# A change to a kernel

A Trainium2 kernel in Tile for eight cores. Each change is traced through the code before it is run; then its result is given, and at the end why.

## The inputs

From the reference program:

~~~python
D_MODEL = 1024
BATCH = 1
SEQ = 2048
DEPTH = 1
D_RNN = D_MODEL
H_R = 16
DH_R = D_RNN // H_R
RG_C = 8.0
CONV_W = 4
D_M = D_MODEL
H_M = 4
DH_M = D_M // H_M
CHUNK = 128
IN_SIZES = [D_RNN, D_RNN, D_M, D_M, D_M, H_M, H_M, D_MODEL, D_MODEL]
D_IN = sum(IN_SIZES)
EPS = 1e-6
kernel_name = "hybrid_rglru_mlstm_gated_block"
_drawn_inputs = setup_float32
def setup_float32(seed: int = 0) -> dict:
    key = jax.random.key(0)
    ks = jax.random.split(key, 24)
    L = DEPTH
    nrm = lambda k, shape, scale: jax.random.normal(k, shape, jnp.float32) * scale
    u = jax.random.uniform(ks[9], (L, D_RNN), jnp.float32, minval=0.9, maxval=0.999)
    s = u ** (1.0 / RG_C)
    rg_lambda = jnp.log(s) - jnp.log1p(-s)
    ml_b_f = jnp.broadcast_to(jnp.linspace(3.0, 6.0, H_M, dtype=jnp.float32), (L, H_M)) + nrm(ks[16], (L, H_M), 0.01)
    return {
        "x": nrm(ks[0], (BATCH, SEQ, D_MODEL), 1.0),
        "g_pre": 1.0 + nrm(ks[1], (L, D_MODEL), 0.05),
        "w_in": nrm(ks[2], (L, D_MODEL, D_IN), D_MODEL ** -0.5),
        "rg_conv_w": nrm(ks[3], (L, CONV_W, D_RNN), CONV_W ** -0.5),
        "rg_conv_b": nrm(ks[4], (L, D_RNN), 0.02),
        "rg_w_a": nrm(ks[5], (L, H_R, DH_R, DH_R), DH_R ** -0.5),
        "rg_b_a": nrm(ks[6], (L, D_RNN), 0.02),
        "rg_w_x": nrm(ks[7], (L, H_R, DH_R, DH_R), DH_R ** -0.5),
        "rg_b_x": nrm(ks[8], (L, D_RNN), 0.02),
        "rg_lambda": rg_lambda,
        "ml_conv_w": nrm(ks[10], (L, CONV_W, D_M), CONV_W ** -0.5),
        "ml_conv_b": nrm(ks[11], (L, D_M), 0.02),
        "ml_w_q": nrm(ks[12], (L, H_M, DH_M, DH_M), DH_M ** -0.5),
        "ml_w_k": nrm(ks[13], (L, H_M, DH_M, DH_M), DH_M ** -0.5),
        "ml_w_v": nrm(ks[14], (L, H_M, DH_M, DH_M), DH_M ** -0.5),
        "ml_b_i": nrm(ks[15], (L, H_M), 0.1),
        "ml_b_f": ml_b_f,
        "ml_norm_g": 1.0 + nrm(ks[17], (L, D_M), 0.05),
        "ml_skip": 1.0 + nrm(ks[18], (L, D_M), 0.05),
        "w_branch_r": nrm(ks[19], (L, D_RNN, D_MODEL), D_RNN ** -0.5),
        "w_branch_m": nrm(ks[20], (L, D_M, D_MODEL), D_M ** -0.5),
        "w_out": nrm(ks[21], (L, D_MODEL, D_MODEL), D_MODEL ** -0.5),
        "g_post": 1.0 + nrm(ks[22], (L, D_MODEL), 0.05),
    }
def setup_float32(seed=0):
    import zlib
    import numpy as np
    out = dict(_drawn_inputs(seed))
    spreads = {}
    factors = {'rg_b_a': 54.384,
     'rg_b_x': 48.522,
     'ml_conv_b': 3.142,
     'ml_b_i': 64.0,
     'ml_skip': 3.763,
     'ml_norm_g': 4.118}
    for name, (base, spread) in spreads.items():
        noise = np.random.default_rng([zlib.crc32(name.encode()), seed]).standard_normal(out[name].shape)
        drawn = base * np.exp(spread * noise) if base else spread * noise
        out[name] = __import__('jax').numpy.asarray(drawn.astype(out[name].dtype))
    for name, factor in factors.items():
        out[name] = (out[name] * factor).astype(out[name].dtype)
    return out
def setup_inputs():
    return {k: jnp.asarray(v).astype(jnp.bfloat16) for k, v in setup_float32(0).items()}
~~~

## The kernel

This version passes the check below. Lines that stand in the diff are not repeated here, as marked.

~~~python
# ... lines 1 to 4 stand in the diff
def input_shard_spec():
    vec = (None, HEADS)
    return {
        "rg_conv_w": (None, None, HEADS),
        "rg_conv_b": vec,
        "rg_w_a": (None, HEADS, None, None),
        "rg_b_a": vec,
        "rg_w_x": (None, HEADS, None, None),
        "rg_b_x": vec,
        "rg_lambda": vec,
        "ml_conv_w": (None, None, HEADS),
        "ml_conv_b": vec,
        "ml_w_q": (None, HEADS, None, None),
        "ml_w_k": (None, HEADS, None, None),
        "ml_w_v": (None, HEADS, None, None),
        "ml_norm_g": vec,
        "ml_skip": vec,
    }
EPS = 1e-6
G8 = [list(range(8))]
def kernel(tc, ins, outs):
    nc = tc.nc
    bf, f32 = mybir.dt.bfloat16, mybir.dt.float32
    ACT = mybir.ActivationFunctionType
    OP = mybir.AluOpType
    AX = mybir.AxisListType
    out = outs[0]
    pid = nc.partition_id()
    half = pid // 4
    head = pid % 4
    eye = np.eye(128, dtype=np.float32)
    tri = np.triu(np.ones((128, 128), np.float32))
    cons_np = np.concatenate([eye, tri, np.ones((128, 128), np.float32)], axis=1)
    fl = np.zeros((8, 128, 8), np.float32)
    for r in range(8):
# ... lines 40 to 94 stand in the diff
            nc.sync.dma_start(out=w_qkv[n][:], in_=ins[n][0, 0, :, :].rearrange("(k p) e -> p k e", p=128))
# ... lines 96 to 156 stand in the diff
                nc.vector.tensor_scalar(xs[:n, :], src, rs[:n, :], scale_extra, OP.mult, OP.mult)
            tp = pt.tile([128, 8, 128], bf, name="tp", tag="tr")
# ... lines 159 to 168 stand in the diff
                nc.tensor.matmul(p[:], lhsT=w[:, k, mt * 128:(mt + 1) * 128], rhs=xT[:, k, nh * 512:(nh + 1) * 512], start=(k == 0), stop=(k == 7))
            return p
        def proj_halo(w, dst):
            for mt in range(2):
# ... lines 173 to 214 stand in the diff
        nc.scalar.activation(lab[:], lab[:], ACT.Exp, scale=-1.0)
        lln = wk.tile([128, 10], f32, name="lln", tag="lln", bufs=1)
        nc.scalar.activation(lln[:], lab[:], ACT.Ln, bias=1.0)
        nc.vector.tensor_scalar(lf[:], lf[:], 0.0, None, OP.min)
        nc.vector.tensor_tensor(lf[:], lf[:], lln[:], OP.subtract)
        s4 = T([128, 3, 2], f32, "s4")
        for j, m in enumerate((4.0, 8.0, -4.0)):
            nc.vector.tensor_scalar(s4[:, j, :], lf[:, 8:10], m, None, OP.mult)
        fp = mmps()
        nc.tensor.matmul(fp[:, 0:8], lhsT=tri_f, rhs=lf[:, 0:8], start=True, stop=True)
        nc.tensor.matmul(fp[:, 8:16], lhsT=ones_f, rhs=lf[:, 0:8], start=True, stop=True)
        fs = T([128, 16], f32, "fs")
        nc.vector.tensor_copy(fs[:], fp[:, 0:16])
        cum = T([128, 8], f32, "cum")
        nc.vector.tensor_tensor_scan(cum[:], fs[:, 8:16], nbig[:].to_broadcast([128, 8]), 0.0, OP.add, OP.max)
        F = T([128, 8], f32, "F")
        nc.vector.tensor_tensor(F[:], cum[:], fs[:, 8:16], OP.subtract)
# ... lines 232 to 242 stand in the diff
        nc.vector.tensor_tensor(sc[:, 0:1], cum[:, 7:8], L[:, 1023:1024], OP.add)
        nc.vector.tensor_scalar(sc[:, 1:2], L[:, 1023:1024], 0.0, cum[:, 7:8], OP.max, OP.add)
        scr = T([128, 8, 2], f32, "scr")
        with tc.collective(replica_groups=G8, shared_outs=[scr[:]], sems=1) as cc:
            n = cc.remote_dma_broadcast_einops(scr[:], sc[:], remote_sem=cc.sems[0], repeat="R p f -> S p R f")
            cc.wait_inc(cc.sems[0], n, acquire=[scr[:]])
        wg = T([128, 8], f32, "wg")
        nc.vector.tensor_tensor(wg[:], g[:], Lend[:], OP.subtract)
        nc.scalar.activation(wg[:], wg[:], ACT.Exp, bias=l64[:])
# ... lines 252 to 259 stand in the diff
                p = mmps()
                for wi in range(4):
                    nc.tensor.matmul(p[:], lhsT=dg_m[:, mt, wi, :], rhs=mx[:, mt, nh * 512 + wi:nh * 512 + wi + 512], start=(wi == 0), stop=False)
                nc.tensor.matmul(p[:], lhsT=cbr[:, mt * 128:(mt + 1) * 128], rhs=onesr[:], start=False, stop=True)
                th = wk.tile([128, 512], bf, name="thc", tag="thc")
                nc.scalar.activation(th[:], p[:], ACT.Tanh, scale=0.5)
                nc.vector.scalar_tensor_tensor(c2[:, mt, nh * 512:(nh + 1) * 512], th[:], 1.0, p[:], OP.add, OP.mult)
        rx = proj_conv_in(w_rx, "rx")
        rg2 = T([128, 4, 2, 1024], bf, "rg2", "b16b")
        u, iu, hs = rg2[:, 0], rg2[:, 1], rg2[:, 2]
        y_r = rg2[:, 3].rearrange("p m (s j) -> p (m s j)", j=128).rearrange("p (s m j) -> p s m j", s=8, m=2)
        rg1 = T([128, 4, 2, 1024], bf, "rg1", "b16c")
        aa = rg1[:, 0:2].rearrange("p a m j -> p (a m j)").bitcast(f32).rearrange("p (m j) -> p m j", m=2)
        b2, sz_r = rg1[:, 2], rg1[:, 3]
        for nh in range(2):
            for mt in range(2):
# ... lines 276 to 287 stand in the diff
            for k in range(2):
# ... lines 289 to 331 stand in the diff
            n = cc.remote_dma_broadcast_einops(hrv[:], hend[:], remote_sem=cc.sems[0], repeat="R p f -> S p R f")
            cc.wait_inc(cc.sems[0], n, acquire=[hrv[:]])
        def zgate(w, s):
            for nh in range(2):
                for mt in range(2):
                    p = proj(w, nh, mt)
                    th = wk.tile([128, 512], bf, name="thz", tag="thc")
# ... lines 339 to 359 stand in the diff
        enm = T([128, 8], f32, "enm")
        nc.vector.tensor_scalar(enm[:], lt[:, 0:8], sin[:, 1:2], None, OP.max)
        nc.vector.tensor_tensor(enm[:], enm[:], F[:], OP.add)
        nc.scalar.activation(enm[:], enm[:], ACT.Exp, scale=-1.0)
        nc.vector.tensor_scalar(L[:], L[:], sin[:, 1:2], None, OP.max)
        M = L
# ... lines 366 to 379 stand in the diff
        q2 = T([128, 2, 1024], bf, "q2")
        for nh in range(2):
            sl = slice(nh * 512, (nh + 1) * 512)
            for mt in range(2):
                p = mmps()
                for k in range(2):
                    nc.tensor.matmul(p[:], lhsT=w_qkv["ml_w_k"][:, k, mt * 128:(mt + 1) * 128], rhs=c2[:, k, sl], start=(k == 0), stop=(k == 1))
                nc.scalar.mul(kT[:, mt, sl], p[:], 1.0 / 64)
                p = mmps()
                for k in range(2):
                    nc.tensor.matmul(p[:], lhsT=w_qkv["ml_w_q"][:, k, mt * 128:(mt + 1) * 128], rhs=c2[:, k, sl], start=(k == 0), stop=(k == 1))
# ... lines 391 to 396 stand in the diff
        rd = T([128, 8], f32, "rd")
        y_m = T([128, 8, 2, 128], bf, "y_m", "c2")
# ... lines 399 to 406 stand in the diff
            p = mmps()
            for cc_ in range(4):
                c = hf * 4 + cc_
                cs = slice(c * 128, (c + 1) * 128)
# ... lines 411 to 416 stand in the diff
                p = mmps()
                nc.tensor.matmul(p[:, 0:257], lhsT=PT[:, c, :], rhs=va[:, c, :], start=True, stop=False)
                if c:
                    for d in range(2):
# ... lines 421 to 430 stand in the diff
            hsl = slice(hf * 4, hf * 4 + 4)
            nc.vector.reciprocal(rd[:, hsl], rd[:, hsl])
            rstd = wk.tile([128, 4], f32, name="rstd", tag="rstd")
            nc.vector.tensor_tensor(rstd[:], rd[:, hsl], rd[:, hsl], OP.mult)
            nc.vector.tensor_tensor(rstd[:], rstd[:], mv[:, hsl, 1], OP.mult)
            nc.vector.tensor_scalar(rstd[:], rstd[:], 4.0 * EPS, None, OP.add)
            nc.gpsimd.tensor_tensor(rstd[:], rstd[:], mhalf[:], OP.pow)
            nc.vector.tensor_tensor(rstd[:], rstd[:], rd[:, hsl], OP.mult)
# ... lines 439 to 479 stand in the diff
            for e in range(2):
                for d in range(8):
                    nc.tensor.matmul(pq[e][:], lhsT=yT[:, d, t * 128:(t + 1) * 128], rhs=w_out[:, d, e * 512:(e + 1) * 512], start=(d == 0), stop=(d == 7))
                jk = wk.tile([128, 512], bf, name="jk", tag="t512")
# ... lines 484 to 498 stand in the diff
~~~

## The check

Each version is built for the chip and then run in the instruction-level simulator with its race detector on. The run must end, and the outputs must be finite and agree with the reference within bounds. A version can fail by a data race, a semaphore race, a deadlock, NaN or inf, wrong values, a read of memory that it has not written, or a refusal by the build. The simulator fills memory that was never written with NaN and refuses most reads of bytes that still belong to an earlier tile. Tile gives a tile its slot at its first write; tiles of one tag take their slots in the order in which the code first writes them, while other ready work may be reordered; a deadlock over slots is found when the kernel is built. The race detector takes semaphore waits and drains, with what follows from them, as order. Queue order serves between TensorE's matmuls and transposes, except in the row-tile case below; on another engine it does not order a compute instruction's write after an earlier compute instruction's read, whatever the distance. It also counts as data races, when nothing orders them, two engines on one PSUM bank and 32-partition quadrant, reads included; two matmuls from different row tiles of one tiling mode into one bank and quadrant; and two Pool instructions in which different Q7 cores both read or both write the same 16 partitions, the cores being counted from each operand's start partition. A wait on an engine's compute instruction covers its earlier compute instructions. Most reads of SBUF or PSUM bytes last written under another tensor's name are refused, padding included.

## Change 1, to the kernel above

~~~diff
--- before.py
+++ after.py
@@ -1,4 +1,6 @@
+import contextlib
 import math
+import ml_dtypes
 import numpy as np
 from concourse import bass, mybir
 HEADS = ("core_b", "hbm")
@@ -40,55 +42,65 @@
         fl[r, :, 0] = r // 4
         fl[r, :, 1 + r % 4] = 1.0
     cons_d = nc.inline_tensor(cons_np, name="cons_tab")
+    consb_d = nc.inline_tensor(np.concatenate([eye, tri], axis=1).astype(ml_dtypes.bfloat16), name="consb_tab")
     flag_d = nc.inline_tensor(fl.reshape(8 * 128, 8), name="flag_tab")
     x = ins["x"]
     w_in = ins["w_in"]
     def wseg(off, n):
         return w_in[0, :, bass.ds(off, n)].rearrange("(k p) c -> p k c", p=128)
-    import contextlib
     with contextlib.ExitStack() as es:
         P = es.enter_context(tc.sbuf_pool(name="per", bufs=1))
         wk = es.enter_context(tc.sbuf_pool(name="wk", bufs=2))
         ps = es.enter_context(tc.psum_pool(name="ps", bufs=4))
+        pf = es.enter_context(tc.psum_pool(name="pf", bufs=2))
         pt = es.enter_context(tc.psum_pool(name="pt", bufs=2))
-        pst = es.enter_context(tc.psum_pool(name="pst", bufs=1))
         def T(shape, dt, name, tag=None):
             return P.tile(shape, dt, name=name, tag=tag or name)
         def mmps(name="mm"):
             return ps.tile([128, 512], f32, name=name, tag="mm")
-        xts = []
-        for i in range(8):
-            xt = wk.tile([128, 1024], bf, name="xt", tag="xt", bufs=3)
-            nc.sync.dma_start(out=xt[:], in_=x[0, bass.ds(half * 1024 + i * 128, 128), :])
-            xts.append(xt)
-            if i == 0:
-                cons = T([128, 384], f32, "cons")
-                nc.sync.dma_start(out=cons[:], in_=cons_d[:, :])
-                flag = T([128, 8], f32, "flag")
-                nc.sync.dma_start(out=flag[:], in_=flag_d[bass.ds(pid * 128, 128), :])
-                prow = T([16, 256], bf, "prow")
-                for r, n in enumerate(["rg_conv_b", "rg_b_a", "rg_b_x", "rg_lambda", "ml_conv_b", "ml_norm_g", "ml_skip"]):
-                    nc.gpsimd.dma_start(out=prow[8 + r:9 + r, :], in_=ins[n][:, :])
-                nc.gpsimd.dma_start(out=prow[0:4, :], in_=ins["rg_conv_w"][0, :, :])
-                nc.gpsimd.dma_start(out=prow[4:8, :], in_=ins["ml_conv_w"][0, :, :])
-                nc.gpsimd.dma_start(out=prow[15:16, :], in_=ins["ml_skip"][:, :])
-                grow = T([8, 128], bf, "grow")
-                nc.gpsimd.dma_start(out=grow[:], in_=ins["g_pre"][0, :].rearrange("(k p) -> k p", p=128))
-            if i == 2:
-                xh = wk.tile([128, 1024], bf, name="xh", tag="xt", bufs=3)
-                nc.sync.dma_start(out=xh[0:16, :], in_=x[0, bass.ds(half * 1008, 16), :])
-            if i == 3:
-                w_mx = T([128, 8, 256], bf, "w_mx", "wA")
-                nc.sync.dma_start(out=w_mx[:], in_=wseg(2048 + head * 256, 256))
+        def flps(name="fl"):
+            return pf.tile([128, 512], f32, name=name, tag="fl")
+        consb = T([128, 256], bf, "consb")
+        nc.scalar.dma_start(out=consb[:], in_=consb_d[:, :])
+        idb, trib = consb[:, 0:128], consb[:, 128:256]
+        grow = T([8, 128], bf, "grow")
+        nc.scalar.dma_start(out=grow[:], in_=ins["g_pre"][0, :].rearrange("(k p) -> k p", p=128))
+        w_if8 = T([128, 8, 8], bf, "w_if8")
+        nc.scalar.dma_start(out=w_if8[:], in_=w_in[0, :, 5120:5128].rearrange("(k p) c -> p k c", p=128))
+        xall = T([128, 8, 1024], bf, "xall", "b16c")
+        xh = T([16, 1024], bf, "xh")
+        flag = T([128, 8], f32, "flag")
         w_o = T([128, 8, 258], bf, "w_o", "wB")
+        w_mx = T([128, 8, 256], bf, "w_mx", "wA")
+        w_rx = T([128, 8, 256], bf, "w_rx", "wC")
+        def load_x(i):
+            nc.sync.dma_start(out=xall[:, i, :], in_=x[0, bass.ds(half * 1024 + i * 128, 128), :])
+        load_x(0)
+        load_x(1)
+        nc.sync.dma_start(out=flag[:], in_=flag_d[bass.ds(pid * 128, 128), :])
         nc.sync.dma_start(out=w_o[:, :, 0:256], in_=wseg(4096 + head * 256, 256))
-        w_if8 = T([128, 8, 8], bf, "w_if8")
-        nc.sync.dma_start(out=w_if8[:], in_=w_in[0, :, 5120:5128].rearrange("(k p) c -> p k c", p=128))
+        load_x(2)
+        load_x(3)
+        nc.sync.dma_start(out=w_mx[:], in_=wseg(2048 + head * 256, 256))
+        load_x(4)
+        nc.sync.dma_start(out=xh[:], in_=x[0, bass.ds(half * 1008, 16), :])
+        load_x(5)
+        load_x(6)
+        load_x(7)
+        cons = T([128, 384], f32, "cons")
+        nc.sync.dma_start(out=cons[:], in_=cons_d[:, :])
+        nc.sync.dma_start(out=w_rx[:], in_=wseg(head * 256, 256))
+        prow = T([16, 256], bf, "prow")
         bif8 = T([128, 2, 4], bf, "bif8")
+        nc.gpsimd.dma_start(out=prow[4:8, :], in_=ins["ml_conv_w"][0, :, :])
+        nc.gpsimd.dma_start(out=prow[0:4, :], in_=ins["rg_conv_w"][0, :, :])
+        for r, n in enumerate(["rg_conv_b", "rg_b_a", "rg_b_x", "rg_lambda", "ml_conv_b", "ml_norm_g", "ml_skip"]):
+            nc.gpsimd.dma_start(out=prow[8 + r:9 + r, :], in_=ins[n][:, :])
+        nc.gpsimd.dma_start(out=prow[15:16, :], in_=ins["ml_skip"][:, :])
         nc.gpsimd.dma_start(out=bif8[:, 0, :], in_=ins["ml_b_i"][0, :].partition_broadcast(128))
         nc.gpsimd.dma_start(out=bif8[:, 1, :], in_=ins["ml_b_f"][0, :].partition_broadcast(128))
-        w_rx = T([128, 8, 256], bf, "w_rx", "wC")
-        nc.sync.dma_start(out=w_rx[:], in_=wseg(head * 256, 256))
+        cbr = T([1, 256], bf, "cbr")
+        nc.gpsimd.dma_start(out=cbr[:], in_=ins["ml_conv_b"][:, :])
         w_qkv = {}
         for n in ("ml_w_k", "ml_w_v", "ml_w_q"):
             w_qkv[n] = T([128, 2, 256], bf, n)
@@ -96,61 +108,51 @@
         w_ga = T([128, 2, 2, 128], bf, "w_ga")
         nc.gpsimd.memset(w_ga[:], 0.0)
         for g, n in enumerate(("rg_w_a", "rg_w_x")):
-            for mt in range(2):
-                for b in range(2):
-                    nc.sync.dma_start(out=w_ga[b * 64:(b + 1) * 64, g, mt, b * 64:(b + 1) * 64], in_=ins[n][0, mt * 2 + b, :, :])
-        w_rz = T([128, 8, 256], bf, "w_rz", "wA")
-        nc.sync.dma_start(out=w_rz[:], in_=wseg(1024 + head * 256, 256))
-        w_mz = T([128, 8, 256], bf, "w_mz", "wB")
-        nc.sync.dma_start(out=w_mz[:], in_=wseg(3072 + head * 256, 256))
+            for b in range(2):
+                nc.sync.dma_start(out=w_ga[b * 64:(b + 1) * 64, g, :, b * 64:(b + 1) * 64], in_=ins[n][0, b::2, :, :].rearrange("m i j -> i m j"))
         xo = T([128, 2, 1024], bf, "xo")
         for t in range(2):
             nc.sync.dma_start(out=xo[:, t, :], in_=x[0, bass.ds(t * 1024 + pid * 128, 128), :])
-        w_g = P.tile([128, 8, 2048], bf, name="w_g", tag="big")
-        for k in range(0, 8, 2):
-            nc.sync.dma_start(out=w_g[:, k:k + 2, :], in_=w_in[0, k * 128:(k + 2) * 128, 5128:7176].rearrange("(k p) c -> p k c", p=128))
+        w_rz = T([128, 8, 256], bf, "w_rz", "wA")
+        nc.sync.dma_start(out=w_rz[:], in_=wseg(1024 + head * 256, 256))
+        w_g = []
+        for gi in range(2):
+            w = T([128, 8, 1024], bf, "w_g%d" % gi, "big%d" % gi)
+            for k in range(0, 8, 4):
+                nc.sync.dma_start(out=w[:, k:k + 4, :], in_=w_in[0, k * 128:(k + 4) * 128, 5128 + gi * 1024:6152 + gi * 1024].rearrange("(k p) c -> p k c", p=128))
+            w_g.append(w)
+        w_mz = T([128, 8, 256], bf, "w_mz", "wB")
+        nc.sync.dma_start(out=w_mz[:], in_=wseg(3072 + head * 256, 256))
+        gpost = T([128, 1024], bf, "gpost")
+        nc.sync.dma_start(out=gpost[:], in_=ins["g_post"][0, :].partition_broadcast(128))
         def load_big(n, tag):
             w = T([128, 8, 1024], bf, n, tag)
             for k in range(0, 8, 4):
                 nc.sync.dma_start(out=w[:, k:k + 4, :], in_=ins[n][0, k * 128:(k + 4) * 128, :].rearrange("(k p) c -> p k c", p=128))
             return w
-        gpost = T([128, 1024], bf, "gpost")
-        nc.sync.dma_start(out=gpost[:], in_=ins["g_post"][0, :].partition_broadcast(128))
         idf, tri_f, ones_f = cons[:, 0:128], cons[:, 128:256], cons[:, 256:384]
-        idb = T([128, 128], bf, "idb")
-        nc.vector.tensor_copy(idb[:], idf)
-        trib = T([128, 128], bf, "trib")
-        nc.vector.tensor_copy(trib[:], tri_f)
-        epsb = T([128, 1], f32, "epsb")
-        nc.vector.memset(epsb[:], EPS)
         l64 = T([128, 1], f32, "l64")
         nc.vector.memset(l64[:], -math.log(64.0))
         nbig = T([128, 1], f32, "nbig")
-        nc.gpsimd.memset(nbig[:], -1e30)
+        nc.vector.memset(nbig[:], -1e30)
         onesr = T([1, 512], bf, "onesr")
         nc.vector.memset(onesr[:], 1.0)
-        pp = pt.tile([128, 64], bf, name="pp", tag="tr")
-        for mt in range(2):
-            nc.tensor.transpose(out=pp[:, mt * 16:(mt + 1) * 16], in_=prow[:, mt * 128:(mt + 1) * 128], identity=idb[0:16, 0:16])
-        nc.tensor.transpose(out=pp[:, 32:40], in_=grow[:], identity=idb[0:8, 0:8])
-        par = T([128, 40], f32, "par")
-        nc.vector.tensor_copy(par[:], pp[:, 0:40])
-        parv = par[:, 0:32].rearrange("p (m r) -> p m r", m=2)
-        gcol = par[:, 32:40]
-        def pv(mt, r):
-            return par[:, mt * 16 + r:mt * 16 + r + 1]
-        NT = 8
+        mhalf = T([128, 4], f32, "mhalf")
+        nc.vector.memset(mhalf[:], -0.5)
+        gt = pt.tile([128, 8], bf, name="gt", tag="tr")
+        nc.tensor.transpose(out=gt[:], in_=grow[:], identity=idb[0:8, 0:8])
+        gcol = T([128, 8], f32, "gcol")
+        nc.vector.tensor_copy(gcol[:], gt[:])
         xT = T([128, 8, 1024], bf, "xT", "b16a")
         xTh = T([128, 8, 3], bf, "xTh")
         xTo = T([128, 8, 256], bf, "xTo")
         def norm_T(src, n, dst, scale_extra=None, cols=slice(0, 128)):
             ss = wk.tile([128, 1], f32, name="ss", tag="ss", bufs=4)
-            xs = wk.tile([128, 1024], bf, name="xs", tag="xs", bufs=2)
-            nc.scalar.activation(xs[:n, :], src, ACT.Square, accum_out=ss[:n, :])
-            sd = wk.tile([128, 1], f32, name="sd", tag="sd", bufs=4)
-            nc.scalar.activation(sd[:n, :], ss[:n, :], ACT.Sqrt, bias=epsb[:n, :], scale=1.0 / 1024)
+            xs = wk.tile([128, 1024], bf, name="xs", tag="xs", bufs=3)
+            nc.scalar.activation(xs[:n, :], src, ACT.Square, scale=1.0 / 32, accum_out=ss[:n, :])
             rs = wk.tile([128, 1], f32, name="rs", tag="rs", bufs=4)
-            nc.vector.reciprocal(rs[:n, :], sd[:n, :])
+            nc.gpsimd.tensor_scalar(ss[:n, :], ss[:n, :], EPS, None, OP.add)
+            nc.gpsimd.tensor_tensor(rs[:n, :], ss[:n, :], mhalf[:n, 0:1], OP.pow)
             if scale_extra is None:
                 nc.vector.tensor_scalar(xs[:n, :], src, rs[:n, :], None, OP.mult)
             else:
@@ -159,10 +161,34 @@
             for k in range(8):
                 nc.tensor.transpose(out=tp[:, k, 0:n], in_=xs[:n, k * 128:(k + 1) * 128], identity=idb[:n, :n])
             w = cols.stop - cols.start
-            nc.vector.tensor_tensor(dst, tp[:, :, cols], gcol.unsqueeze(2).to_broadcast([128, 8, w]), OP.mult)
-        for i in range(NT):
-            norm_T(xts[i][:], 128, xT[:, :, i * 128:(i + 1) * 128])
-        norm_T(xh[0:16, :], 16, xTh[:], scale_extra=flag[0:16, 0:1], cols=slice(13, 16))
+            nc.vector.tensor_tensor(dst, tp[:, :, cols], gcol[:].unsqueeze(2).to_broadcast([128, 8, w]), OP.mult)
+        wsel = wk.tile([128, 8, 2, 4], f32, name="wsel", tag="wsel", bufs=1)
+        bif = T([128, 2], f32, "bif")
+        to = T([128, 8, 256], bf, "to")
+        pre = T([128, 2, 8], f32, "pre")
+        def ogate(i):
+            p = mmps()
+            for k in range(8):
+                nc.tensor.matmul(p[:, 0:258], lhsT=xT[:, k, i * 128:(i + 1) * 128], rhs=w_o[:, k, :], start=(k == 0), stop=(k == 7))
+            nc.scalar.activation(to[:, i, :], p[:, 0:256], ACT.Tanh, scale=0.5)
+            nc.vector.tensor_copy(pre[:, :, i], p[:, 256:258])
+        for i in range(8):
+            norm_T(xall[:, i, :], 128, xT[:, :, i * 128:(i + 1) * 128])
+            if i == 0:
+                nc.vector.tensor_tensor(wsel[:].rearrange("p k t h -> p (k t) h"), w_if8[:].rearrange("p k (t h) -> p (k t) h", t=2), flag[:, 1:5].unsqueeze(1).to_broadcast([128, 16, 4]), OP.mult)
+                with nc.allow_low_precision(reason="one-hot selection"):
+                    nc.vector.tensor_reduce(w_o[:, :, 256:258], wsel[:], AX.X, OP.add)
+            ogate(i)
+            if i == 3:
+                norm_T(xh[:], 16, xTh[:], scale_extra=flag[0:16, 0:1], cols=slice(13, 16))
+        pp = pt.tile([128, 32], bf, name="pp", tag="tr")
+        for mt in range(2):
+            nc.tensor.transpose(out=pp[:, mt * 16:(mt + 1) * 16], in_=prow[:, mt * 128:(mt + 1) * 128], identity=idb[0:16, 0:16])
+        par = T([128, 32], f32, "par")
+        nc.vector.tensor_copy(par[:], pp[:])
+        parv = par[:].rearrange("p (m r) -> p m r", m=2)
+        def pv(mt, r):
+            return par[:, mt * 16 + r:mt * 16 + r + 1]
         def proj(w, nh, mt):
             p = mmps()
             for k in range(8):
@@ -173,42 +199,30 @@
                 p = mmps()
                 for k in range(8):
                     nc.tensor.matmul(p[:, 0:3], lhsT=w[:, k, mt * 128:(mt + 1) * 128], rhs=xTh[:, k, :], start=(k == 0), stop=(k == 7))
-                nc.scalar.copy(dst[:, mt, 0:3], p[:, 0:3])
+                nc.vector.tensor_copy(dst[:, mt, 0:3], p[:, 0:3])
         def proj_conv_in(w, name):
             d = T([128, 2, 1028], bf, name, name)
             for nh in range(2):
                 for mt in range(2):
                     p = proj(w, nh, mt)
                     nc.scalar.copy(d[:, mt, 3 + nh * 512:3 + (nh + 1) * 512], p[:])
-            proj_halo(w, d)
+                if nh == 0:
+                    proj_halo(w, d)
             return d
         def diags(row, name):
             dg = T([128, 2, 4, 128], bf, name, name)
             for mt in range(2):
                 for wi in range(4):
-                    nc.vector.tensor_scalar(dg[:, mt, wi, :], idb[:], pv(mt, row + wi), None, OP.mult)
+                    nc.gpsimd.tensor_scalar(dg[:, mt, wi, :], idb, pv(mt, row + wi), None, OP.mult)
             return dg
         dg_m = diags(4, "dg_m")
         dg_r = diags(0, "dg_r")
-        mx = proj_conv_in(w_mx, "mx")
-        wsel = wk.tile([128, 8, 2, 4], f32, name="wsel", tag="wsel", bufs=1)
-        nc.vector.tensor_tensor(wsel[:].rearrange("p k t h -> p (k t) h"), w_if8[:].rearrange("p k (t h) -> p (k t) h", t=2), flag[:, 1:5].unsqueeze(1).to_broadcast([128, 16, 4]), OP.mult)
-        with nc.allow_low_precision(reason="one-hot selection"):
-            nc.vector.tensor_reduce(w_o[:, :, 256:258], wsel[:], AX.X, OP.add)
         bsel = wk.tile([128, 2, 4], f32, name="bsel", tag="bsel", bufs=1)
         nc.vector.tensor_tensor(bsel[:], bif8[:], flag[:, 1:5].unsqueeze(1).to_broadcast([128, 2, 4]), OP.mult)
-        bif = T([128, 2], f32, "bif")
         nc.vector.tensor_reduce(bif[:], bsel[:], AX.X, OP.add)
-        to = T([128, 8, 256], bf, "to")
-        pre = T([128, 2, 8], f32, "pre")
-        for i in range(8):
-            p = mmps()
-            for k in range(8):
-                nc.tensor.matmul(p[:, 0:258], lhsT=xT[:, k, i * 128:(i + 1) * 128], rhs=w_o[:, k, :], start=(k == 0), stop=(k == 7))
-            nc.scalar.activation(to[:, i, :], p[:, 0:256], ACT.Tanh, scale=0.5)
-            nc.vector.tensor_tensor(pre[:, :, i], p[:, 256:258], bif[:], OP.add)
+        nc.vector.tensor_scalar(pre[:, 0, :], pre[:, 0, :], bif[:, 0:1], None, OP.add)
         lf = T([128, 10], f32, "lf")
-        nc.vector.tensor_copy(lf[:, 0:8], pre[:, 1, :])
+        nc.vector.tensor_scalar(lf[:, 0:8], pre[:, 1, :], bif[:, 1:2], None, OP.add)
         nc.vector.tensor_copy(lf[:, 8:10], parv[:, :, 11])
         lab = wk.tile([128, 10], f32, name="lab", tag="lab", bufs=1)
         nc.scalar.activation(lab[:], lf[:], ACT.Abs)
@@ -232,11 +246,12 @@
         nc.vector.tensor_tensor(F[:], F[:], fs[:, 0:8], OP.add)
         g = T([128, 8], f32, "g")
         nc.vector.tensor_tensor(g[:], pre[:, 0, :], F[:], OP.subtract)
-        gb = pst.tile([128, 1024], f32, name="gb", tag="st")
-        for c in range(8):
-            nc.tensor.matmul(gb[:, c * 128:(c + 1) * 128], lhsT=g[:, c:c + 1].to_broadcast([128, 128]), rhs=idf, start=True, stop=True)
         L = T([128, 1024], f32, "L")
-        nc.vector.tensor_tensor_scan(L[:], gb[:], nbig[:].to_broadcast([128, 1024]), -1e30, OP.max, OP.max)
+        for nh in range(2):
+            gb = mmps("gb")
+            for c in range(4):
+                nc.tensor.matmul(gb[:, c * 128:(c + 1) * 128], lhsT=g[:, nh * 4 + c:nh * 4 + c + 1].to_broadcast([128, 128]), rhs=idf, start=True, stop=True)
+            nc.vector.tensor_tensor_scan(L[:, nh * 512:(nh + 1) * 512], gb[:], nbig[:].to_broadcast([128, 512]), -1e30 if nh == 0 else L[:, 511:512], OP.max, OP.max)
         Lend = T([128, 8], f32, "Lend")
         nc.vector.tensor_copy(Lend[:], L[:].rearrange("p (c j) -> p c j", j=128)[:, :, 127])
         sc = T([128, 2], f32, "sc")
@@ -252,8 +267,7 @@
         dec = T([128, 8], f32, "dec")
         nc.vector.tensor_tensor(dec[:, 1:8], Lend[:, 0:7], Lend[:, 1:8], OP.subtract)
         nc.scalar.activation(dec[:, 1:8], dec[:, 1:8], ACT.Exp)
-        cbr = T([1, 256], bf, "cbr")
-        nc.gpsimd.dma_start(out=cbr[:], in_=ins["ml_conv_b"][:, :])
+        mx = proj_conv_in(w_mx, "mx")
         c2 = T([128, 2, 1024], bf, "c2", "c2")
         for nh in range(2):
             for mt in range(2):
@@ -276,12 +290,12 @@
                 p = mmps()
                 for wi in range(4):
                     nc.tensor.matmul(p[:], lhsT=dg_r[:, mt, wi, :], rhs=rx[:, mt, nh * 512 + wi:nh * 512 + wi + 512], start=(wi == 0), stop=(wi == 3))
-                nc.scalar.activation(u[:, mt, nh * 512:(nh + 1) * 512], p[:], ACT.Identity, bias=pv(mt, 8))
+                nc.vector.tensor_scalar(u[:, mt, nh * 512:(nh + 1) * 512], p[:], pv(mt, 8), None, OP.add)
         kw = T([128, 8, 256], bf, "kw", "kw")
         va = T([128, 8, 257], bf, "va")
         nc.gpsimd.memset(va[:, :, 256:257], 1.0)
         Cst = T([128, 8, 2, 257], bf, "Cst")
-        for c in range(8):
+        def state(c):
             pk = mmps()
             for k in range(2):
                 nc.tensor.matmul(pk[:, 0:256], lhsT=c2[:, k, c * 128:(c + 1) * 128], rhs=w_qkv["ml_w_k"][:, k, :], start=(k == 0), stop=(k == 1))
@@ -289,43 +303,46 @@
                 nc.tensor.matmul(pk[:, 256:512], lhsT=mx[:, k, 3 + c * 128:3 + (c + 1) * 128], rhs=w_qkv["ml_w_v"][:, k, :], start=(k == 0), stop=(k == 1))
             nc.vector.tensor_scalar(kw[:, c, :], pk[:, 0:256], wg[:, c:c + 1], None, OP.mult)
             nc.scalar.copy(va[:, c, 0:256], pk[:, 256:512])
-            st = pst.tile([128, 2, 512], f32, name="st", tag="st")
             for d in range(2):
-                nc.tensor.matmul(st[:, d, 0:257], lhsT=kw[:, c, d * 128:(d + 1) * 128], rhs=va[:, c, :], start=True, stop=True)
-            if c == 0:
-                nc.vector.tensor_copy(Cst[:, 0, :, :], st[:, :, 0:257])
-            else:
-                nc.vector.scalar_tensor_tensor(Cst[:, c, :, :], Cst[:, c - 1, :, :], dec[:, c:c + 1], st[:, :, 0:257], OP.mult, OP.add)
+                st = mmps("st")
+                nc.tensor.matmul(st[:, 0:257], lhsT=kw[:, c, d * 128:(d + 1) * 128], rhs=va[:, c, :], start=True, stop=True)
+                if c == 0:
+                    nc.vector.tensor_copy(Cst[:, 0, d, :], st[:, 0:257])
+                else:
+                    nc.vector.scalar_tensor_tensor(Cst[:, c, d, :], Cst[:, c - 1, d, :], dec[:, c:c + 1], st[:, 0:257], OP.mult, OP.add)
+        hba = T([128, 2, 2], f32, "hba")
+        nc.vector.tensor_scalar(hba[:], parv[:, :, 9:11], 0.5, None, OP.mult)
+        def rg_gate(mt, nh):
+            sl = slice(nh * 512, (nh + 1) * 512)
+            pa = mmps()
+            nc.tensor.matmul(pa[:], lhsT=w_ga[:, 0, mt, :], rhs=u[:, mt, sl], start=True, stop=True)
+            px = mmps()
+            nc.tensor.matmul(px[:], lhsT=w_ga[:, 1, mt, :], rhs=u[:, mt, sl], start=True, stop=True)
+            tr = wk.tile([128, 512], f32, name="tr", tag="trr")
+            nc.scalar.activation(tr[:], pa[:], ACT.Tanh, bias=hba[:, mt, 0:1], scale=0.5)
+            nc.scalar.activation(px[:], px[:], ACT.Tanh, bias=hba[:, mt, 1:2], scale=0.5)
+            nc.scalar.activation(pa[:], tr[:], ACT.Tanh, bias=s4[:, 2, mt:mt + 1], scale=s4[:, 2, mt:mt + 1])
+            nc.scalar.activation(aa[:, mt, sl], tr[:], ACT.Exp, bias=s4[:, 0, mt:mt + 1], scale=s4[:, 0, mt:mt + 1])
+            a2 = wk.tile([128, 512], bf, name="a2", tag="a2")
+            nc.scalar.activation(a2[:], tr[:], ACT.Exp, bias=s4[:, 1, mt:mt + 1], scale=s4[:, 1, mt:mt + 1])
+            nc.vector.scalar_tensor_tensor(iu[:, mt, sl], px[:], 1.0, u[:, mt, sl], OP.add, OP.mult)
+            nc.vector.scalar_tensor_tensor(b2[:, mt, sl], a2[:], 1.0, pa[:], OP.add, OP.mult)
+        for mt in range(2):
+            for nh in range(2):
+                rg_gate(mt, nh)
+                state(4 * mt + 2 * nh)
+                state(4 * mt + 2 * nh + 1)
         Crv = T([128, 8, 514], bf, "Crv", "Crv")
         with tc.collective(replica_groups=G8, shared_outs=[Crv[:]], sems=1) as cc:
             n = cc.remote_dma_broadcast_einops(Crv[:], Cst[:, 7, :, :].rearrange("p d e -> p (d e)"), remote_sem=cc.sems[0], repeat="R p f -> S p R f")
             cc.wait_inc(cc.sems[0], n, acquire=[Crv[:]])
-        hba = T([128, 2, 2], f32, "hba")
-        nc.vector.tensor_scalar(hba[:], parv[:, :, 9:11], 0.5, None, OP.mult)
-        for mt in range(2):
-            for nh in range(2):
-                sl = slice(nh * 512, (nh + 1) * 512)
-                pa = mmps()
-                nc.tensor.matmul(pa[:], lhsT=w_ga[:, 0, mt, :], rhs=u[:, mt, sl], start=True, stop=True)
-                px = mmps()
-                nc.tensor.matmul(px[:], lhsT=w_ga[:, 1, mt, :], rhs=u[:, mt, sl], start=True, stop=True)
-                tr = wk.tile([128, 512], f32, name="tr", tag="trr")
-                nc.scalar.activation(tr[:], pa[:], ACT.Tanh, bias=hba[:, mt, 0:1], scale=0.5)
-                nc.scalar.activation(px[:], px[:], ACT.Tanh, bias=hba[:, mt, 1:2], scale=0.5)
-                nc.scalar.activation(pa[:], tr[:], ACT.Tanh, bias=s4[:, 2, mt:mt + 1], scale=s4[:, 2, mt:mt + 1])
-                nc.scalar.activation(aa[:, mt, sl], tr[:], ACT.Exp, bias=s4[:, 0, mt:mt + 1], scale=s4[:, 0, mt:mt + 1])
-                a2 = wk.tile([128, 512], bf, name="a2", tag="a2")
-                nc.scalar.activation(a2[:], tr[:], ACT.Exp, bias=s4[:, 1, mt:mt + 1], scale=s4[:, 1, mt:mt + 1])
-                nc.vector.scalar_tensor_tensor(iu[:, mt, sl], px[:], 1.0, u[:, mt, sl], OP.add, OP.mult)
-                nc.vector.scalar_tensor_tensor(b2[:, mt, sl], a2[:], 1.0, pa[:], OP.add, OP.mult)
         for mt in range(2):
             nc.scalar.activation(b2[:, mt, :], b2[:, mt, :], ACT.Sqrt, scale=0.25)
             nc.vector.tensor_tensor(iu[:, mt, :], b2[:, mt, :], iu[:, mt, :], OP.mult)
         bb = iu
         hend = T([128, 2], f32, "hend")
         for mt in range(2):
-            hl = hs[:, mt, :]
-            nc.vector.tensor_tensor_scan(hl, aa[:, mt, :], bb[:, mt, :], 0.0, OP.mult, OP.add)
+            nc.vector.tensor_tensor_scan(hs[:, mt, :], aa[:, mt, :], bb[:, mt, :], 0.0, OP.mult, OP.add)
             nc.vector.tensor_copy(hend[:, mt:mt + 1], hs[:, mt, 1023:1024])
         hrv = T([128, 8, 2], f32, "hrv")
         with tc.collective(replica_groups=G8, shared_outs=[hrv[:]], sems=1) as cc:
@@ -339,21 +356,11 @@
                     nc.scalar.activation(th[:], p[:], ACT.Tanh, scale=0.5)
                     nc.vector.scalar_tensor_tensor(s[:, mt, nh * 512:(nh + 1) * 512], th[:], 1.0, p[:], OP.add, OP.mult)
         zgate(w_rz, sz_r)
-        hin = T([128, 2], f32, "hin")
-        nc.vector.tensor_scalar(hin[:], hrv[:, bass.ds(head, 1), :].rearrange("p a b -> p (a b)"), flag[:, 0:1], None, OP.mult)
-        for mt in range(2):
-            nc.vector.tensor_tensor_scan(hs[:, mt, :], aa[:, mt, :], bb[:, mt, :], hin[:, mt:mt + 1], OP.mult, OP.add)
-            nc.vector.tensor_tensor(y_r[:, :, mt, :], hs[:, mt, :].rearrange("p (s j) -> p s j", j=128), sz_r[:, mt, :].rearrange("p (s j) -> p s j", j=128), OP.mult)
-        ya = T([128, 2, 8, 2, 128], bf, "ya")
-        with tc.collective(replica_groups=G8, shared_outs=[ya[:]], sems=1) as cc:
-            n = cc.remote_dma_broadcast_einops(ya[:, 0, :, :, :].rearrange("p s m j -> p s (m j)"), y_r.rearrange("p s m j -> p s (m j)"), remote_sem=cc.sems[0], rearrange="R p S f -> S p R f")
-            cc.wait_inc(cc.sems[0], n, acquire=[ya[:, 0, :, :, :]])
         sz_m = T([128, 2, 1024], bf, "sz_m", "mx")
         zgate(w_mz, sz_m)
+        w_br_r = load_big("w_branch_r", "b16a")
         sin = T([128, 2], f32, "sin")
         nc.vector.tensor_scalar(sin[:], scr[:, bass.ds(head, 1), :].rearrange("p a b -> p (a b)"), flag[:, 0:1], None, OP.mult)
-        Cin = T([128, 2, 257], bf, "Cin")
-        nc.vector.tensor_scalar(Cin[:].rearrange("p d e -> p (d e)"), Crv[:, bass.ds(head, 1), :].rearrange("p a b -> p (a b)"), flag[:, 0:1], None, OP.mult)
         lt = mmps()
         for c in range(8):
             nc.tensor.matmul(lt[:, c:c + 1], lhsT=L[0:1, c * 128:(c + 1) * 128], rhs=ones_f[0:1, 0:1], start=True, stop=True)
@@ -366,14 +373,14 @@
         W = T([128, 8, 128], bf, "W", "dg_m")
         EE = T([128, 2, 1024], bf, "EE", "kw")
         E1, E2 = EE[:, 0], EE[:, 1]
-        nc.gpsimd.memset(E1[:, 0:128], 0.0)
+        nc.vector.memset(E1[:, 0:128], 0.0)
         for c in range(8):
             cs = slice(c * 128, (c + 1) * 128)
             nc.scalar.activation(W[:, c, :], M[:, cs], ACT.Exp, bias=g[:, c:c + 1], scale=-1.0)
             if c:
                 nc.scalar.activation(E1[:, cs], M[:, cs], ACT.Exp, bias=Lend[:, c - 1:c], scale=-1.0)
         nc.scalar.activation(E2, M[:], ACT.Exp, bias=sin[:, 0:1], scale=-1.0)
-        nc.vector.tensor_tensor(W[:], W[:], trib[:].unsqueeze(1).to_broadcast([128, 8, 128]), OP.min)
+        nc.vector.tensor_tensor(W[:], W[:], trib.unsqueeze(1).to_broadcast([128, 8, 128]), OP.min)
         kT = T([128, 2, 1024], bf, "kT")
         qT = T([128, 2, 1024], bf, "qT")
         q1 = T([128, 2, 1024], bf, "q1")
@@ -391,6 +398,19 @@
                 nc.scalar.copy(qT[:, mt, sl], p[:])
                 nc.vector.tensor_tensor(q1[:, mt, sl], p[:], E1[:, sl], OP.mult)
                 nc.vector.tensor_tensor(q2[:, mt, sl], p[:], E2[:, sl], OP.mult)
+        hin = T([128, 2], f32, "hin")
+        nc.vector.tensor_scalar(hin[:], hrv[:, bass.ds(head, 1), :].rearrange("p a b -> p (a b)"), flag[:, 0:1], None, OP.mult)
+        for mt in range(2):
+            nc.vector.tensor_tensor_scan(hs[:, mt, :], aa[:, mt, :], bb[:, mt, :], hin[:, mt:mt + 1], OP.mult, OP.add)
+            nc.vector.tensor_tensor(y_r[:, :, mt, :], hs[:, mt, :].rearrange("p (s j) -> p s j", j=128), sz_r[:, mt, :].rearrange("p (s j) -> p s j", j=128), OP.mult)
+        ya_r = T([128, 8, 2, 128], bf, "ya_r")
+        with tc.collective(replica_groups=G8, shared_outs=[ya_r[:]], sems=1) as cc:
+            n = cc.remote_dma_broadcast_einops(ya_r[:].rearrange("p s m j -> p s (m j)"), y_r.rearrange("p s m j -> p s (m j)"), remote_sem=cc.sems[0], rearrange="R p S f -> S p R f")
+            cc.wait_inc(cc.sems[0], n, acquire=[ya_r[:]])
+        w_br_m = load_big("w_branch_m", "b16c")
+        w_out = load_big("w_out", "b16b")
+        Cin = T([128, 2, 257], bf, "Cin")
+        nc.vector.tensor_scalar(Cin[:].rearrange("p d e -> p (d e)"), Crv[:, bass.ds(head, 1), :].rearrange("p a b -> p (a b)"), flag[:, 0:1], None, OP.mult)
         PT = T([128, 8, 128], bf, "PT", "dg_r")
         z = to
         mv = T([128, 8, 2], f32, "mv")
@@ -399,8 +419,6 @@
         skc = T([128, 2, 1024], bf, "skc", "rx")
         hsk = T([128, 2], f32, "hsk")
         nc.vector.tensor_scalar(hsk[:], parv[:, :, 14], 0.5, None, OP.mult)
-        mhalf = T([128, 4], f32, "mhalf")
-        nc.vector.memset(mhalf[:], -0.5)
         for mt in range(2):
             nc.vector.tensor_scalar(skc[:, mt, :], c2[:, mt, :], hsk[:, mt:mt + 1], None, OP.mult)
         for hf in range(2):
@@ -411,6 +429,7 @@
                 for k in range(2):
                     nc.tensor.matmul(p[:, cc_ * 128:(cc_ + 1) * 128], lhsT=kT[:, k, cs], rhs=qT[:, k, cs], start=(k == 0), stop=(k == 1))
             nc.vector.tensor_tensor(PT[:, hf * 4:(hf + 1) * 4, :].rearrange("p c j -> p (c j)"), W[:, hf * 4:(hf + 1) * 4, :].rearrange("p c j -> p (c j)"), p[:], OP.mult)
+        for hf in range(2):
             for cc_ in range(4):
                 c = hf * 4 + cc_
                 cs = slice(c * 128, (c + 1) * 128)
@@ -421,10 +440,10 @@
                         nc.tensor.matmul(p[:, 0:257], lhsT=q1[:, d, cs], rhs=Cst[:, c - 1, d, :], start=False, stop=False)
                 for d in range(2):
                     nc.tensor.matmul(p[:, 0:257], lhsT=q2[:, d, cs], rhs=Cin[:, d, :], start=False, stop=(d == 1))
+                nc.vector.scalar_tensor_tensor(z[:, c, :], to[:, c, :], 1.0, p[:, 0:256], OP.add, OP.mult)
                 dm = wk.tile([128, 1], f32, name="dm", tag="dm")
                 nc.vector.tensor_scalar(dm[:], p[:, 256:257], enm[:, c:c + 1], None, OP.max)
                 nc.vector.scalar_tensor_tensor(rd[:, c:c + 1], p[:, 256:257], -1.0, dm[:], OP.mult, OP.max)
-                nc.vector.scalar_tensor_tensor(z[:, c, :], to[:, c, :], 1.0, p[:, 0:256], OP.add, OP.mult)
                 bs = wk.tile([128, 6], f32, name="bs", tag="bs")
                 nc.vector.bn_stats(bs[:], z[:, c, :])
                 nc.vector.bn_aggr(mv[:, c, :], bs[:])
@@ -439,41 +458,48 @@
             tps = [pt.tile([128, 512], bf, name="htp%d" % m, tag="tr") for m in range(2)]
             for cc_ in range(4):
                 c = hf * 4 + cc_
-                hn = wk.tile([128, 256], bf, name="hn", tag="hn")
+                hn = wk.tile([128, 256], bf, name="hn", tag="hn", bufs=4)
                 nc.vector.tensor_scalar(hn[:], z[:, c, :], mv[:, c, 0:1], rstd[:, cc_:cc_ + 1], OP.subtract, OP.mult)
                 for mt in range(2):
-                    nc.tensor.transpose(out=tps[mt][:, cc_ * 128:(cc_ + 1) * 128], in_=hn[:, mt * 128:(mt + 1) * 128], identity=idb[:])
+                    nc.tensor.transpose(out=tps[mt][:, cc_ * 128:(cc_ + 1) * 128], in_=hn[:, mt * 128:(mt + 1) * 128], identity=idb)
             for mt in range(2):
                 sl = slice(hf * 512, (hf + 1) * 512)
                 ym1 = wk.tile([128, 512], bf, name="ym1", tag="t512")
                 nc.vector.scalar_tensor_tensor(ym1[:], tps[mt][:], pv(mt, 13), skc[:, mt, sl], OP.mult, OP.add)
                 nc.vector.tensor_tensor(y_m[:, hsl, mt, :], ym1[:].rearrange("p (s j) -> p s j", j=128), sz_m[:, mt, sl].rearrange("p (s j) -> p s j", j=128), OP.mult)
-        with tc.collective(replica_groups=G8, shared_outs=[ya[:]], sems=1) as cc:
-            n = cc.remote_dma_broadcast_einops(ya[:, 1, :, :, :].rearrange("p s m j -> p s (m j)"), y_m[:].rearrange("p s m j -> p s (m j)"), remote_sem=cc.sems[0], rearrange="R p S f -> S p R f")
-            cc.wait_inc(cc.sems[0], n, acquire=[ya[:, 1, :, :, :]])
+        ya_m = T([128, 8, 2, 128], bf, "ya_m")
+        with tc.collective(replica_groups=G8, shared_outs=[ya_m[:]], sems=1) as cc:
+            n = cc.remote_dma_broadcast_einops(ya_m[:].rearrange("p s m j -> p s (m j)"), y_m[:].rearrange("p s m j -> p s (m j)"), remote_sem=cc.sems[0], rearrange="R p S f -> S p R f")
+            cc.wait_inc(cc.sems[0], n, acquire=[ya_m[:]])
         for t in range(2):
             norm_T(xo[:, t, :], 128, xTo[:, :, t * 128:(t + 1) * 128])
-        tg = T([128, 8, 2, 256], bf, "tg", "Crv")
-        for d in range(8):
-            p = mmps()
-            for gi in range(2):
-                for k in range(8):
-                    nc.tensor.matmul(p[:, gi * 256:(gi + 1) * 256], lhsT=w_g[:, k, gi * 1024 + d * 128:gi * 1024 + (d + 1) * 128], rhs=xTo[:, k, :], start=(k == 0), stop=(k == 7))
-            nc.scalar.activation(tg[:, d, :, :].rearrange("p a b -> p (a b)"), p[:], ACT.Tanh, scale=0.5)
-        w_br = [load_big("w_branch_r", "b16b"), load_big("w_branch_m", "b16a")]
-        w_out = load_big("w_out", "b16c")
+        tg = T([128, 2, 8, 256], bf, "tg")
+        for gi in range(2):
+            for d2 in range(4):
+                p = flps()
+                for dd in range(2):
+                    d = d2 * 2 + dd
+                    for k in range(8):
+                        nc.tensor.matmul(p[:, dd * 256:(dd + 1) * 256], lhsT=w_g[gi][:, k, d * 128:(d + 1) * 128], rhs=xTo[:, k, :], start=(k == 0), stop=(k == 7))
+                nc.scalar.activation(tg[:, gi, d2 * 2:d2 * 2 + 2, :].rearrange("p a b -> p (a b)"), p[:], ACT.Tanh, scale=0.5)
         yT = T([128, 8, 256], bf, "yT", "wC")
-        for d in range(8):
-            p = mmps()
-            for gi in range(2):
-                for kk in range(8):
-                    h_, m_ = kk // 2, kk % 2
-                    nc.tensor.matmul(p[:, gi * 256:(gi + 1) * 256], lhsT=w_br[gi][:, kk, d * 128:(d + 1) * 128], rhs=ya[:, gi, h_::4, m_, :], start=(kk == 0), stop=(kk == 7))
-            yg = wk.tile([128, 512], bf, name="yg", tag="t512")
-            nc.vector.scalar_tensor_tensor(yg[:], tg[:, d, :, :].rearrange("p a b -> p (a b)"), 1.0, p[:], OP.add, OP.mult)
-            nc.vector.tensor_tensor(yT[:, d, :], yg[:, 0:256], yg[:, 256:512], OP.add)
+        for gi, (w, ya) in enumerate(((w_br_r, ya_r), (w_br_m, ya_m))):
+            for d2 in range(4):
+                p = flps() if gi == 0 else mmps()
+                for dd in range(2):
+                    d = d2 * 2 + dd
+                    for kk in range(8):
+                        h_, m_ = kk // 2, kk % 2
+                        nc.tensor.matmul(p[:, dd * 256:(dd + 1) * 256], lhsT=w[:, kk, d * 128:(d + 1) * 128], rhs=ya[:, h_::4, m_, :], start=(kk == 0), stop=(kk == 7))
+                tgs = tg[:, gi, d2 * 2:d2 * 2 + 2, :].rearrange("p a b -> p (a b)")
+                yts = yT[:, d2 * 2:d2 * 2 + 2, :].rearrange("p a b -> p (a b)")
+                if gi == 0:
+                    nc.vector.scalar_tensor_tensor(yts, tgs, 1.0, p[:], OP.add, OP.mult)
+                else:
+                    yg = wk.tile([128, 512], bf, name="yg", tag="t512")
+                    nc.vector.scalar_tensor_tensor(yg[:], tgs, 1.0, p[:], OP.add, OP.mult)
+                    nc.vector.tensor_tensor(yts, yts, yg[:], OP.add)
         fin = T([128, 2, 1024], bf, "fin", "wA")
-        frv = P.tile([128, 2, 8, 1024], bf, name="frv", tag="big")
         for t in range(2):
             pq = [mmps(), mmps()]
             s2 = wk.tile([128, 2], f32, name="s2", tag="s2")
@@ -484,15 +510,15 @@
                 nc.scalar.activation(jk[:], pq[e][:], ACT.Square, accum_out=s2[:, e:e + 1])
             r2 = wk.tile([128, 1], f32, name="r2", tag="r2")
             nc.vector.tensor_tensor(r2[:], s2[:, 0:1], s2[:, 1:2], OP.add)
-            nc.vector.tensor_scalar(r2[:], r2[:], 1.0 / (1024 * 16), EPS, OP.mult, OP.add)
+            nc.vector.tensor_scalar(r2[:], r2[:], 1.0 / 1024, 16.0 * EPS, OP.mult, OP.add)
             nc.gpsimd.tensor_tensor(r2[:], r2[:], mhalf[:, 0:1], OP.pow)
-            nc.vector.tensor_scalar(r2[:], r2[:], 0.25, None, OP.mult)
+            frv = T([128, 8, 1024], bf, "frv%d" % t, "big%d" % t)
             for e in range(2):
                 es_ = slice(e * 512, (e + 1) * 512)
                 on = wk.tile([128, 512], bf, name="on", tag="t512")
                 nc.vector.scalar_tensor_tensor(on[:], pq[e][:], r2[:], gpost[:, es_], OP.mult, OP.mult)
                 nc.vector.tensor_tensor(fin[:, t, es_], on[:], xo[:, t, es_], OP.add)
             with tc.collective(replica_groups=G8, shared_outs=[frv[:]], sems=1) as cc:
-                n = cc.remote_dma_broadcast_einops(frv[:, t, :, :], fin[:, t, :], remote_sem=cc.sems[0], repeat="R p f -> S p R f")
-                cc.wait_inc(cc.sems[0], n, acquire=[frv[:, t, :, :]])
-            nc.sync.dma_start(out=out[0, t * 1024:(t + 1) * 1024, :].rearrange("(r p) f -> p r f", p=128), in_=frv[:, t, :, :])
+                n = cc.remote_dma_broadcast_einops(frv[:], fin[:, t, :], remote_sem=cc.sems[0], repeat="R p f -> S p R f")
+                cc.wait_inc(cc.sems[0], n, acquire=[frv[:]])
+            nc.sync.dma_start(out=out[0, t * 1024:(t + 1) * 1024, :].rearrange("(r p) f -> p r f", p=128), in_=frv[:])
~~~

### Trace

1. The diff, in order.
 - Imports and `consb_d`, a bf16 inline table holding eye and tri.
 - PSUM pools: `pst` goes, `pf` (2 bufs, tag "fl") comes.
 - Loads: `xall` (tag "b16c") replaces the "xt" ring; `xh` gets its own tile; `consb` replaces `idb` and `trib`; `cbr` loads earlier.
 - `w_ga` loads with 3-D DMAs. `w_g` splits into two tiles, tags "big0" and "big1".
 - `norm_T`: Sqrt and reciprocal become a Pool add and pow; "xs" goes to 3 bufs.
 - `ogate` runs inside the norm loop; `par` shrinks to 32 columns.
 - `diags` moves to Pool; the gate bias is added after the loop; the `gb` scan is split in halves.
 - `state` is interleaved with `rg_gate`, with `st` in "mm".
 - `hin`, `ya_r`, `Cin` and the branch weight loads move; `ya` splits in two.
 - `hn` goes to 4 bufs; `tg` gets its own tag; the branch sums are reordered; the `r2` scaling changes; `frv` splits in two.

2. PSUM. `ps` 4, `pf` 2 and `pt` 2 give 8 slots. `tp` is 8*128*2 = 2048 bytes, and `mm` and `fl` are 512*4 = 2048. Eight banks of 2 KiB per partition: it fits exactly.

3. `w_ga`. Does `b::2` select the same blocks? The core's shard has 16/4 = 4 heads. For b=0 it takes 0 and 2, for b=1 it takes 1 and 3; `mt * 2 + b` gave the same. The destination keeps partitions in dim 0, `b * 64:(b + 1) * 64`. The `memset` comes first. Closed.

4. `norm_T`. `scale=1.0 / 32` before Square gives the sum of x²/1024, then `EPS` is added and the power is -0.5: the same value. `ss`, `rs` and `mhalf` are SBUF fp32 and start at partition 0, so core k keeps partitions 16k to 16k+15 in both Pool instructions. The second reads the `ss` that the first wrote, a dependency that Tile tracks. `mhalf` is set before the first use.
 At the end, (s/16384+EPS)^-0.5 times 0.25 equals (s/1024+16 EPS)^-0.5. Closed.

5. Are `consb`, `gcol` and `pp` written before they are read? `idb` and `trib` are views of the DMA-written `consb`. `gt` has 8 columns from one transpose and `pp` 32 from two of 16, even unit-step runs, as the Trainium skill's PSUM page wants for 2-byte transposes. `prow` rows 0-3, 4-7, 8-14 and 15 are all loaded. No printed or diffed line still uses `epsb`. `diags` on Pool reads only SBUF (`idb`, `par`). Closed.

6. `ogate(0)` needs columns 256:258 of `w_o`; the `if i == 0:` block writes them just before. `pre` gets all eight columns, then `bif` is added for input gates in place and for forget gates into `lf`. The values match the old per-chunk add.

7. The scan. At nh=0 the initial value is -1e30; at nh=1 it is `L[:, 511:512]`, the running max. `lhsT` picks columns 0-3, then 4-7. Each `gb` half fills 512 columns of one bank. The result equals the single scan. Closed.

8. State order. `state(4 * mt + 2 * nh)` and its successor run 0,1 / 2,3 / 4,5 / 6,7, so `Cst[:, c - 1]` exists each time. The "mm" ring of 4 takes pa, px, pk, st, st; each is consumed by the code of its own call, so no reader stands behind the slot it would have to release.

9. Tags.
 - "b16c": `xall`, `rg1`, `w_br_m`. The last read of `rg1` (`aa`, `sz_r`) is in the `y_r` loop, ahead of `w_br_m`.
 - "b16a": `xT` is last read by `zgate(w_mz, sz_m)`, then `w_br_r` loads.
 - "b16b": `y_r` is sent, then `w_out` loads.
 - "mx": `sz_m` is written after all states.
 - "wA": `w_rz` waits on the sync queue for `w_mx`, last read by `proj_conv_in`; what this needs (`w_mx`, `xT`, `xh` and `flag` among it) is queued earlier. "wB": `w_mz` waits for the ogates, likewise.
 - "big0" and "big1": `w_g` is read by the `tg` matmuls, before either `frv`.
 No cycle.

10. Branch sums. `w_g[gi]` uses columns `d * 128` of its own 1024; `tg[:, gi, d2 * 2:d2 * 2 + 2]` matches the two `dd` halves of `p`. The `dd` groups in a bank run one after another on disjoint columns, so the second start clears bits, not data. `yT` is set at gi=0 and added to at gi=1. Closed.

11. SBUF space. Growth: `xh` 2048, a third `xs` 2048, `tg` out of "Crv" 8192, two more `hn` 1024; given back, "xt" 6144 and small tiles. Net is about 7 KiB, so the total is formed, per partition.
 - b16a, b16b, b16c: 49152; big0, big1: 32768. Sum 81920.
 - Twelve of 4096 (wA, wC, xo, xTo, to, L, c2, kw, kT, qT, q1, q2): 49152. Sum 131072.
 - `ya_r`, `ya_m`: 8192. Sum 139264.
 - wB 4128, mx, rx and va 4112 each: 16464. Sum 155728.
 - Cst and Crv, 8224 each. Sum 172176.
 - `w_qkv` 3072; gpost, dg_m, dg_r 6144. Sum 181392.
 - xh 2048, tg 8192. Sum 191632.
 - cons 1536, w_ga 1024, onesr 1024, Cin 1056, consb, prow and cbr 512 each, grow 256, w_if8 128: 6560. Sum 198192.
 - Small tiles padded to 32 bytes: about 1280. Sum 199472.

12. The "wk" pool: xs 6144, trr 4096, thc 2048, a2 2048, hn 4*512 = 2048, t512 2048, wsel 256, ss and rs 256, the rest about 480: 19424. Total 199472 + 19424 = 218896 bytes.

13. The limit. The Trainium skill's SBUF page gives 224 KiB active minus 16 KiB of DMA-descriptor scratch, about 208 KiB = 212992 bytes. The new total is about 5900 over.
 Does the count disagree with the passing code? Before: 218896 - 2048 - 2048 - 8192 - 1024 + 6144, plus about 160 for `epsb`, `sd` and the wider `par` less `gcol`, is about 211890. That fits with about 1100 to spare.

14. Can any added tile share? `T` sets `tag=tag or name`, so `tg` has its own slot in "per". `Crv` still holds 8224 in the same pool, and both pools stay open for the whole kernel. `xh` likewise. Nothing in the diff frees 5.9 KB elsewhere. The excess stands unless the builder's real budget exceeds the stated 208 KiB.

15. Weighing. Dataflow, order, PSUM and values close in steps 2 to 10. The one fault is the SBUF total, set by `tg` leaving "Crv" while `xh`, `xs` and `hn` also grow. It would be met when slots are laid out, before any run. The doubt is the "about" in the limit. The forecast is a refusal for lack of space.

Verdict before the run: the build refuses it (chance of passing: 30 in 100).

### Result

The version was refused by the build.

~~~text
ValueError: Not enough space for pool "wk" with 18.96875 kb per partition, max_allocated=0 in MemoryType.SB. There was 13 kb per partition left
Pool allocated at kernel.py:53
~~~

## Trying a fix

Steps 11 to 14 found it. The message's 18.96875 kb is step 12's 19424 bytes for "wk"; 13 kb left means 6112 missing. `tg` leaving "Crv" added 8192. A repair must free 6112 in "per", and `Crv`, dead after `Cin`, frees enough alone.

~~~diff
--- before.py
+++ after.py
@@ -474,5 +474,5 @@
         for t in range(2):
             norm_T(xo[:, t, :], 128, xTo[:, :, t * 128:(t + 1) * 128])
-        tg = T([128, 2, 8, 256], bf, "tg")
+        tg = T([128, 2, 8, 256], bf, "tg", "Crv")
         for gi in range(2):
             for d2 in range(4):
~~~

The "Crv" slot keeps 8224 bytes and holds the 8192 of `tg`, so 21504 bytes remain for the 19424 of "wk", 2080 to spare. The first write of `tg` waits for `Cin`, which stands earlier and needs nothing of `tg`, so no cycle arises. The three `xs`, four `hn`, the split tiles and the "fl" pool stay. The risk is a race or a slot deadlock elsewhere in the large change that the refusal hid. Chance of passing: 77 in 100.

The patched version passed the check.

The run confirms that returning `tg` to the "Crv" slot makes both pools fit, and the rest of the change passes; it was not run on a chip. The patch cures the fault. It gives up the separate slot of `tg`, so its first write waits for the `Cin` read of `Crv`. The 2080 bytes to spare take the printed "13 kb" as exact. The space need not come from "per" alone, as was written before the run: bytes taken off "wk" count as well. Dropping the added buffers of "xs" and "hn" instead frees 3072 bytes, too little.

## Why change 1 failed

Each tag takes its largest tile times its buffers, padded to 32 bytes, and all SBUF pools open together must fit in about 208 KiB per partition. That limit is on the Trainium skill's SBUF page. Before the change `tg` shared "Crv" and `xh` sat in the "xt" ring, and the total was 211936 of about 212,800 bytes. The change gives `tg` 8192 bytes and `xh` 2048 of their own, adds 3072 for "xs" and "hn" and gives back the 6144 of "xt", which with the small tiles makes 218944.

On a chip. The build refuses this version, so no program exists and nothing reaches a chip.

The trace in hindsight. The forecast was right. Steps 11 to 13 decided it. One figure in step 11 is slightly low: `mx`, `rx` and `va` are counted at 4112 bytes, but padded to 32 bytes each takes 4128, so the totals of steps 11 to 13 are 48 bytes short, which does not change the verdict. The corrected 199520 for "per" leaves 13472 bytes of 208 KiB, about 13.2 KiB, where the message prints 13; whether that figure is rounded or further bytes are uncounted is not shown. The shortage is thus 5952 to 6112 bytes. The result settles the doubt in steps 14 and 15: the builder's real budget is smaller than the sum. Steps 2 to 10 were not put to a run by the refused version. The patched version, which differs in the tag of `tg` alone, passed the check, so the refusal hid no second fault that the check can see.

To carry over. When a change gives a tile its own tag or raises `bufs` in a nearly full kernel, add up every tag's largest tile times its buffers over all SBUF pools, padded to 32 bytes, and compare with about 208 KiB.
